# Hybrid S5 state-space and causal attention block with squared-ReLU feed-forward

A Trainium2 kernel in Tile, and a series of changes to it. Each change is traced through the code, then its result is given.

The kernel runs one block over 256 tokens of width 1024: an S5 state-space branch and a causal attention branch from one normalised input, gated, merged and projected, then a squared-ReLU feed-forward. Weights stream through three `w_raw` slots, are split into high and low float32r parts by Scalar and Vector, and TensorE sums three products per tile into the `ps_acc` banks, or for `ff1` into `aux` slots. Every `piece` call makes one `bg.run` call, which advances the S5 and attention generators between weight matmuls: calls 1 to 4 belong to the ssm chunk, 5 to 8 to k, 9 to 12 to q, 13 to 16 to v and 17 to 32 to the gates. Under `tc.manual_schedule()` the order in which these generators issue work is the order of each engine's queue. The generators share the four `aux` PSUM slots, and data dependencies on tiles order the engines against each other.

## The inputs

The reference program's inputs, by name, type and shape:

~~~text
x: float32 [1, 256, 1024]
g_pre_mix: float32 [1, 1024]
w_in: float32 [1, 1024, 4096]
lam_re: float32 [1, 32, 64]
lam_im: float32 [1, 32, 64]
log_dt: float32 [1, 32]
b_re: float32 [1, 32, 64, 16]
b_im: float32 [1, 32, 64, 16]
c_re: float32 [1, 32, 16, 64]
c_im: float32 [1, 32, 16, 64]
d_skip: float32 [1, 512]
w_glu: float32 [1, 512, 512]
b_glu: float32 [1, 512]
w_branch_a: float32 [1, 512, 1024]
w_branch_b: float32 [1, 512, 1024]
w_out: float32 [1, 1024, 1024]
g_post_mix: float32 [1, 1024]
g_pre_ffn: float32 [1, 1024]
w_ff1: float32 [1, 1024, 4096]
w_ff2: float32 [1, 4096, 1024]
g_post_ffn: float32 [1, 1024]
~~~

## The kernel

This version passes the check below.

~~~python
from contextlib import ExitStack
import numpy as np
import concourse.bass as bass
import concourse.tile as tile
from concourse import mybir
from concourse._compat import with_exitstack
F32 = mybir.dt.float32
F32R = mybir.dt.float32r
I32 = mybir.dt.int32
AF = mybir.ActivationFunctionType
ALU = mybir.AluOpType
AX = mybir.AxisListType
PSUM = bass.MemoryType.PSUM
P = 128
T = 256
D = 1024
KT = D // P
NI = 16
L = 4
NB = T // L
EPS = 1e-6
NEG = -1e30
MAGIC = 12582912.0
TWO_PI = 6.283185307179586
C1 = 6.28125
C2 = 0.0019350051879882812
C3 = 3.019916e-07
C23 = TWO_PI - C1
PI_IN = 3.1415925
HALVES = ((slice(0, 64), slice(0, 16)), (slice(64, 128), slice(16, 32)))
def bcast(t, n):
    return t.unsqueeze(2).to_broadcast([P, t.shape[1], n])
def interleave(*gens):
    gens = list(gens)
    while gens:
        for g in list(gens):
            if next(g, "end") == "end":
                gens.remove(g)
def pair_b(t):
    return t.unsqueeze(1).to_broadcast([P, 2, T])
class Background:
    def __init__(self):
        self.tasks = []
        self.now = 0
    def add(self, gen):
        self.tasks.append([gen, 0])
    def run(self, budget):
        self.now += 1
        for t in list(self.tasks):
            first = True
            while (budget > 0 or first) and t[1] <= self.now:
                first = False
                c = next(t[0], None)
                if c is None:
                    self.tasks.remove(t)
                    break
                if isinstance(c, tuple):
                    t[1] = self.now + c[1]
                else:
                    budget -= c
    def done(self, gen):
        return all(t[0] is not gen for t in self.tasks)
    def finish(self, gen):
        for t in list(self.tasks):
            if t[0] is gen:
                for _ in gen:
                    pass
                self.tasks.remove(t)
@with_exitstack
def tile_hybrid_block(ctx, tc, a, out, taps=None):
    nc = tc.nc
    ctx.enter_context(tc.manual_schedule())
    taps = taps or {}
    def tap(name, t):
        if name in taps:
            nc.sync.dma_start(out=taps[name], in_=t)
    const = ctx.enter_context(tc.tile_pool(name="const", bufs=1))
    wts = ctx.enter_context(tc.tile_pool(name="wts", bufs=1))
    small = ctx.enter_context(tc.tile_pool(name="small", bufs=2))
    ps_acc = ctx.enter_context(tc.tile_pool(name="ps_acc", bufs=4, space=PSUM))
    ps_aux = ctx.enter_context(tc.tile_pool(name="ps_aux", bufs=4, space=PSUM))
    def acc():
        t = ps_acc.tile([P, 2, T], F32, name="acc")
        return t
    def aux(shape=(P, 2, T)):
        t = ps_aux.tile(list(shape), F32, name="aux", tag="aux")
        return t
    W_IN = ("ssm", "k", "q", "v", "ga0", "ga1", "gb0", "gb1")
    srcs = {n: a["w_in"][c] for c, n in enumerate(W_IN)}
    srcs.update(glu=a["w_glu"], ba0=a["w_ba"][0], ba1=a["w_ba"][1], bb0=a["w_bb"][0], bb1=a["w_bb"][1],
                wo0=a["w_out"][0], wo1=a["w_out"][1])
    G = 8
    for g in range(G):
        srcs["ff1_%d" % g] = a["w_ff1"][g]
        srcs["ff2_%d" % g] = a["w_ff2"][g]
    order = list(W_IN) + ["bb0", "glu", "bb1", "ba0", "ba1", "wo0", "wo1", "ff1_0"]
    for g in range(1, G):
        order += ["ff1_%d" % g, "ff2_%d" % (g - 1)]
    order.append("ff2_%d" % (G - 1))
    pieces = []
    for n in order:
        flat = srcs[n].rearrange("p k n -> p (k n)")
        pieces += [flat[:, c:c + 1024] for c in range(0, flat.shape[1], 1024)]
    RAW, HL, BUDGET = 3, 5, 1.6
    raws, hls = [], []
    bg = Background()
    state = {"i": 0}
    def load(upto):
        while len(raws) < min(upto, len(pieces)):
            j = len(raws)
            raw = wts.tile([P, 1024], F32, name="w_raw", bufs=RAW)
            raws.append(raw)
            for c in ((0, 512), (512, 1024)) if j == 0 else ((0, 1024),):
                nc.sync.dma_start(out=raw[:, c[0]:c[1]], in_=pieces[j][:, c[0]:c[1]])
    def split_piece(upto):
        while len(hls) < min(upto, len(pieces)):
            j = len(hls)
            load(j + 1)
            hi, lo = hl_tiles()
            nc.scalar.activation(hi, raws[j], AF.Copy)
            nc.vector.tensor_sub(lo, raws[j], hi.bitcast(F32))
            load(j + 1 + RAW)
    def hl_tiles():
        hi = wts.tile([P, 1024], F32R, name="w_hi", bufs=HL)
        lo = wts.tile([P, 1024], F32R, name="w_lo", bufs=HL)
        hls.append((hi, lo))
        return hi, lo
    def split_half(j, h):
        hi, lo = hl_tiles() if h == 0 else hls[j]
        cs = slice(512 * h, 512 * h + 512)
        nc.scalar.activation(hi[:, cs], raws[j][:, cs], AF.Copy)
        nc.vector.tensor_sub(lo[:, cs], raws[j][:, cs], hi[:, cs].bitcast(F32))
    def piece(budget=BUDGET, ahead=3):
        i = state["i"]
        state["i"] += 1
        split_piece(i + 1 + ahead)
        bg.run(budget)
        return hls[i]
    def three(o, wh, wl, xh, xl, start, stop):
        nc.tensor.matmul(o, lhsT=wh, rhs=xh, start=start, stop=False)
        nc.tensor.matmul(o, lhsT=wh, rhs=xl, start=False, stop=False)
        nc.tensor.matmul(o, lhsT=wl, rhs=xh, start=False, stop=stop)
    def chunk(kts, xh, xl, get=acc, budget=BUDGET, tail=False):
        ps = [get(), get()]
        for kp in range(kts // 2):
            hi, lo = piece(budget)
            last = kp == kts // 2 - 1
            km = ([(k2, m) for m in range(4) for k2 in range(2)] if tail and last
                  else [(k2, m) for k2 in range(2) for m in range(4)])
            for k2, m in km:
                kt = 2 * kp + k2
                ws = slice(512 * k2 + P * m, 512 * k2 + P * m + P)
                three(ps[m // 2][:, m % 2, :], hi[:, ws], lo[:, ws], xh[:, kt, :], xl[:, kt, :],
                      start=(kt == 0 and m % 2 == 0), stop=(kt == kts - 1 and m % 2 == 1))
        return ps
    spar = const.tile([P, 3, NI], F32, name="spar")
    cols = const.tile([P, 36], F32, name="cols")
    shp = const.tile([P, 448], F32, name="shp")
    dsk = const.tile([32, NI, 32], F32, name="dsk")
    nc.scalar.dma_start(out=cols, in_=a["cols"])
    nc.scalar.dma_start(out=spar, in_=a["spar"])
    nc.gpsimd.dma_start(out=shp, in_=a["shp"])
    nc.gpsimd.dma_start(out=dsk, in_=a["dskip"])
    g_pre, g_post, g_pre_f, g_post_f = (cols[:, 8 * i:8 * i + 8] for i in range(4))
    b_glu = cols[:, 32:36]
    ident = shp[:, 0:128]
    mask = shp[:, 128:384]
    aidx = shp[:, 384:448]
    ones = const.tile([P, 2], F32, name="ones")
    nc.vector.memset(ones, 1.0)
    mhalf = const.tile([P, 2], F32, name="mhalf")
    nc.vector.memset(mhalf, -0.5)
    half_pi = const.tile([P, 1], F32, name="half_pi")
    nc.vector.memset(half_pi, 1.5707963267948966)
    warm = const.tile([P, 1], F32, name="warm")
    nc.scalar.activation(warm, half_pi, AF.Sin)
    def add_sums(ss, sq, first, last):
        for tt in range(2):
            nc.tensor.matmul(ss[:, tt:tt + 1], lhsT=sq[:, tt * P:(tt + 1) * P], rhs=ones[:, 0:1],
                             start=(first and tt == 0), stop=(last and tt == 1))
    def rstd_col(ss):
        ms = small.tile([P, 2], F32, name="ms")
        nc.vector.tensor_scalar(ms, ss, 1.0 / D, EPS, op0=ALU.mult, op1=ALU.add)
        rc = small.tile([P, 2], F32, name="rc", bufs=1)
        nc.gpsimd.tensor_tensor(rc, ms, mhalf, op=ALU.pow)
        return rc
    def rstd_rows(rc):
        pb = aux()
        for tt in range(2):
            nc.tensor.matmul(pb[:, 0, tt * P:(tt + 1) * P], lhsT=rc[:, tt:tt + 1].to_broadcast([P, P]),
                             rhs=ident, start=(tt == 0), stop=(tt == 1))
        return pb[:, 0, :]
    def split(hi, lo, src):
        nc.scalar.activation(hi, src, AF.Copy)
        nc.vector.tensor_sub(lo, src, hi.bitcast(F32))
    gates = ctx.enter_context(tc.tile_pool(name="gates", bufs=1))
    sg = [gates.tile([P, KT, T], F32, name="sg%d" % i) for i in range(2)]
    phase1 = ExitStack()
    qkv = phase1.enter_context(tc.tile_pool(name="qkv", bufs=1))
    qT = qkv.tile([P, 4, T], F32, name="qT")
    kT = qkv.tile([P, 4, T], F32, name="kT")
    v_tok = qkv.tile([P, 2, 512], F32, name="v_tok")
    u = qkv.tile([P, 4, L, NB], F32, name="u", tag="uv")
    xh = qkv.tile([P, KT, T], F32R, name="xh")
    xl = qkv.tile([P, KT, T], F32R, name="xl")
    att = Attention(nc, phase1.enter_context(tc.tile_pool(name="att", bufs=1)), mask, ident, aux)
    s5_pool = ExitStack()
    sp = s5_pool.enter_context(tc.tile_pool(name="s5", bufs=1))
    s5 = S5(nc, sp, aux, ident, aidx, half_pi, dsk, tap)
    s5.load(a["bc"])
    xT = sp.tile([P, KT, T], F32, name="xT", tag="Tl")
    nc.sync.dma_start(out=xT[:, 0, :], in_=a["x"][:, 0, :])
    load(1)
    nc.sync.dma_start(out=xT[:, 1, :], in_=a["x"][:, 1, :])
    for j in range(1, 4):
        nc.sync.dma_start(out=xT[:, 2 * j:2 * j + 2, :], in_=a["x"][:, 2 * j:2 * j + 2, :])
        load(j + 1 if j < 3 else 3)
    xw = sp.tile([P, 2, 2, T], F32, name="xw", tag="tA")
    xsum = xw[:, 0]
    def x_tile(kt):
        nc.scalar.activation(xh[:, kt, :], xT[:, kt, :], AF.Copy, scale=g_pre[:, kt:kt + 1])
        nc.vector.scalar_tensor_tensor(xl[:, kt, :], in0=xT[:, kt, :], scalar=g_pre[:, kt:kt + 1],
                                       in1=xh[:, kt, :].bitcast(F32), op0=ALU.mult, op1=ALU.subtract)
    def x_square(j):
        sq = xw[:, 1] if j else xsum
        x2 = xT[:, 2 * j:2 * j + 2, :]
        nc.gpsimd.tensor_tensor(sq, x2, x2, op=ALU.mult)
        if j:
            nc.gpsimd.tensor_tensor(xsum, xsum, sq, op=ALU.add)
    x_tile(0)
    split_half(0, 0)
    x_tile(1)
    split_half(0, 1)
    for j in range(4):
        x_square(j)
        s5.zero(j)
        if 0 < j < 3:
            x_tile(2 * j)
            x_tile(2 * j + 1)
            split_piece(j + 1)
        if j == 1:
            s5.exp_dt(spar)
    s5.angles()
    x_tile(6)
    x_tile(7)
    def x_norm():
        yield "lag", 3
        ss = aux((P, 2))
        for m in range(2):
            add_sums(ss, xsum[:, m, :], first=(m == 0), last=(m == 1))
        state["rs_c"] = rstd_col(ss)
        yield 0.1
    rs_b = small.tile([P, T], F32, name="rs_b", tag="rs_b", bufs=1)
    xn_task = x_norm()
    bg.add(xn_task)
    yv = {}
    def s5_first():
        s5.sines()
        yield "lag", 2
        s5.powers()
        yield "lag", 1
        yield from s5.matrices(sp.tile([P, 2, NI, 32], F32, name="B0", tag="Tl"))
        yield from s5.rotation(0)
    first_task = s5_first()
    bg.add(first_task)
    ps = chunk(KT, xh, xl)
    bg.finish(xn_task)
    rs_c = state["rs_c"]
    nc.scalar.activation(rs_b, rstd_rows(rs_c), AF.Copy)
    for m in range(4):
        nc.vector.tensor_tensor(u[:, m].rearrange("p b a -> p a b"),
                                ps[m // 2][:, m % 2, :].rearrange("p (a b) -> p a b", b=L),
                                rs_b.rearrange("p (a b) -> p a b", b=L), op=ALU.mult)
    tap("u", u)
    def s5_rest():
        for q in range(4):
            for be in range(4):
                nc.sync.dma_start(out=s5.U4[32 * be:32 * be + 32, q::4, :],
                                  in_=u[32 * q:32 * q + 32, :, 3 - be, :])
                if be % 2 and q < 2:
                    yield "lag", 1
        while not bg.done(first_task):
            yield "lag", 1
        yield from s5.transposes()
        yield from s5.states(0)
        yield from s5.rotation(1)
        yield from s5.local()
        yield from s5.outputs(0)
        yield from s5.states(1)
        yield from s5.outputs(1)
        yv["v"] = v = qkv.tile([P, 4, L, NB], F32, name="v", tag="uv")
        for b in range(4):
            for q in range(4):
                eng = nc.sync if q % 2 else nc.scalar
                eng.dma_start(out=v[32 * q:32 * q + 32, :, b, :], in_=s5.y[32 * b:32 * b + 32, q::4, :])
            yield 1.0
    s5_task = s5_rest()
    bg.add(s5_task)
    def evac(dst, ps):
        for j in range(2):
            nc.vector.tensor_tensor(dst[:, 2 * j:2 * j + 2, :], ps[j], pair_b(rs_b), op=ALU.mult)
    evac(kT, chunk(KT, xh, xl))
    evac(qT, chunk(KT, xh, xl))
    att_task = att.run(qT, kT, v_tok)
    bg.add(att_task)
    pv = [acc(), acc()]
    pvf = [t.rearrange("p a b -> p (a b)") for t in pv]
    for kp in range(4):
        hi, lo = piece()
        for k2 in range(2):
            kt = 2 * kp + k2
            ws = slice(512 * k2, 512 * k2 + 512)
            for tt in range(2):
                ts = slice(tt * P, tt * P + P)
                nc.tensor.matmul(pvf[tt], lhsT=xh[:, kt, ts], rhs=hi[:, ws], start=(kt == 0), stop=False)
                nc.tensor.matmul(pvf[tt], lhsT=xh[:, kt, ts], rhs=lo[:, ws], start=False, stop=False)
                nc.tensor.matmul(pvf[tt], lhsT=xl[:, kt, ts], rhs=hi[:, ws], start=False, stop=(kt == KT - 1))
    for tt in range(2):
        nc.scalar.activation(v_tok[:, tt, :], pvf[tt], AF.Copy, scale=rs_c[:, tt:tt + 1])
    def gate(g, c):
        ps = chunk(KT, xh, xl)
        for j in range(2):
            s = sg[g][:, 4 * c + 2 * j:4 * c + 2 * j + 2, :]
            nc.vector.tensor_tensor(s, ps[j], pair_b(rs_b), op=ALU.mult)
    def sigmoid(g, c):
        for j in range(2):
            s = sg[g][:, 4 * c + 2 * j:4 * c + 2 * j + 2, :]
            nc.scalar.activation(s, s, AF.Sigmoid)
    for g in range(2):
        for c in range(2):
            gate(g, c)
    bg.finish(s5_task)
    bg.finish(att_task)
    s5_pool.close()
    yb_h, yb_l = att.yb_h, att.yb_l
    v = yv["v"]
    tap("vT", v)
    mid = phase1.enter_context(tc.tile_pool(name="mid", bufs=1))
    v_h = mid.tile([P, 4, T], F32R, name="v_h")
    v_l = mid.tile([P, 4, T], F32R, name="v_l")
    ya_h = mid.tile([P, 4, T], F32R, name="ya_h")
    ya_l = mid.tile([P, 4, T], F32R, name="ya_l")
    mg_h = mid.tile([P, KT, T], F32R, name="mg_h")
    mg_l = mid.tile([P, KT, T], F32R, name="mg_l")
    vf = v.rearrange("p m b a -> p m (b a)")
    for j in range(2):
        js = slice(2 * j, 2 * j + 2)
        split(v_h[:, js, :], v_l[:, js, :], vf[:, js, :])
    def branch_b(c):
        pb = chunk(4, yb_h, yb_l)
        for j in range(2):
            s = sg[1][:, 4 * c + 2 * j:4 * c + 2 * j + 2, :]
            nc.vector.tensor_tensor(s, pb[j], s, op=ALU.mult)
    sigmoid(1, 0)
    branch_b(0)
    sigmoid(1, 1)
    ps = chunk(4, v_h, v_l)
    sigmoid(0, 0)
    sigmoid(0, 1)
    for m in range(4):
        sgl = mid.tile([P, L, NB], F32, name="sgl", bufs=2)
        nc.scalar.activation(sgl.rearrange("p b a -> p (b a)"), ps[m // 2][:, m % 2, :], AF.Sigmoid,
                             bias=b_glu[:, m:m + 1])
        nc.vector.tensor_tensor(sgl, sgl, v[:, m], op=ALU.mult)
        split(ya_h[:, m, :].rearrange("p (a b) -> p b a", b=L),
              ya_l[:, m, :].rearrange("p (a b) -> p b a", b=L), sgl)
    branch_b(1)
    for c in range(2):
        pa = chunk(4, ya_h, ya_l)
        for j in range(2):
            ms = slice(4 * c + 2 * j, 4 * c + 2 * j + 2)
            nc.vector.tensor_tensor(sg[0][:, ms, :], pa[j], sg[0][:, ms, :], op=ALU.mult)
            nc.vector.tensor_tensor(sg[0][:, ms, :], sg[0][:, ms, :], sg[1][:, ms, :], op=ALU.add)
            split(mg_h[:, ms, :], mg_l[:, ms, :], sg[0][:, ms, :])
    mix = sg[1]
    msum = small.tile([P, T], F32, name="msum", bufs=1)
    def square_sums(ss, m, src, dst, g, n=8):
        sq = small.tile([P, T], F32, name="sq1", bufs=3)
        nc.scalar.activation(sq, src, AF.Square)
        if dst is not None:
            nc.scalar.activation(dst, src, AF.Copy, scale=g[:, m:m + 1])
        if m == 0:
            nc.gpsimd.tensor_copy(msum, sq)
        elif m < 6:
            nc.gpsimd.tensor_tensor(msum, msum, sq, op=ALU.add)
        else:
            if m == 6:
                add_sums(ss, msum, first=True, last=False)
            add_sums(ss, sq, first=False, last=(m == 7))
    ss = None
    for c in range(2):
        ps = chunk(KT, mg_h, mg_l, tail=(c == 1))
        if c == 1:
            ss = aux((P, 2))
        for m in range(4):
            square_sums(ss, 4 * c + m, ps[m // 2][:, m % 2, :], mix[:, 4 * c + m, :], g_post)
    rm = rstd_rows(rstd_col(ss))
    phase1.close()
    ffn = ctx.enter_context(tc.tile_pool(name="ffn", bufs=1))
    xres = ffn.tile([P, KT, T], F32, name="xres")
    nc.sync.dma_start(out=xres, in_=a["x"])
    hf = ffn.tile([P, KT, T], F32, name="hf")
    h_h = ffn.tile([P, KT, T], F32R, name="h_h")
    h_l = ffn.tile([P, KT, T], F32R, name="h_l")
    for m in range(KT):
        nc.vector.tensor_tensor(mix[:, m, :], mix[:, m, :], rm, op=ALU.mult)
        eng = nc.gpsimd if m % 2 else nc.vector
        eng.tensor_tensor(hf[:, m, :], mix[:, m, :], xres[:, m, :], op=ALU.add)
        nc.scalar.activation(h_h[:, m, :], hf[:, m, :], AF.Copy, scale=g_pre_f[:, m:m + 1])
        nc.vector.scalar_tensor_tensor(h_l[:, m, :], in0=hf[:, m, :], scalar=g_pre_f[:, m:m + 1],
                                       in1=h_h[:, m, :].bitcast(F32), op0=ALU.mult, op1=ALU.subtract)
    po = [acc() for _ in range(4)]
    rh_b = small.tile([P, T], F32, name="rh_b", tag="rs_b", bufs=1)
    def ff1(g):
        ps = chunk(KT, h_h, h_l, get=aux)
        if g == 0:
            ss = aux((P, 2))
            for m in range(KT):
                square_sums(ss, m, hf[:, m, :], None, None)
            nc.scalar.activation(rh_b, rstd_rows(rstd_col(ss)), AF.Copy)
        f_h = ffn.tile([P, 4, T], F32R, name="f_h", bufs=2)
        f_l = ffn.tile([P, 4, T], F32R, name="f_l", bufs=2)
        for j in range(2):
            js = slice(2 * j, 2 * j + 2)
            r = ffn.tile([P, 2, T], F32, name="r", bufs=2)
            nc.vector.scalar_tensor_tensor(r, in0=ps[j], scalar=0.0, in1=pair_b(rh_b),
                                           op0=ALU.max, op1=ALU.mult)
            nc.scalar.activation(f_h[:, js, :], r, AF.Square)
            nc.gpsimd.tensor_tensor(r, r, r, op=ALU.mult)
            nc.vector.tensor_sub(f_l[:, js, :], r, f_h[:, js, :].bitcast(F32))
        return f_h, f_l
    def ff2(g, f_h, f_l):
        last = g == G - 1
        ws = [piece() for _ in range(4)] if last else None
        for k, m in ([(k, m) for m in range(8) for k in range(4)] if last
                     else [(k, m) for k in range(4) for m in range(8)]):
            if not last and m == 0:
                hi, lo = piece()
            elif last:
                hi, lo = ws[k]
            s = slice(P * m, P * m + P)
            three(po[m // 2][:, m % 2, :], hi[:, s], lo[:, s], f_h[:, k, :], f_l[:, k, :],
                  start=(g == 0 and k == 0 and m % 2 == 0), stop=(last and k == 3 and m % 2 == 1))
    prev = None
    for g in range(G):
        cur = ff1(g)
        if prev is not None:
            ff2(g - 1, *prev)
        prev = cur
    ff2(G - 1, *prev)
    fg = sg[0]
    ss = aux((P, 2))
    for m in range(KT):
        square_sums(ss, m, po[m // 2][:, m % 2, :], fg[:, m, :], g_post_f)
    rf = rstd_rows(rstd_col(ss))
    for m in range(KT):
        nc.vector.tensor_tensor(fg[:, m, :], fg[:, m, :], rf, op=ALU.mult)
        eng = nc.gpsimd if m % 2 else nc.vector
        eng.tensor_tensor(fg[:, m, :], fg[:, m, :], hf[:, m, :], op=ALU.add)
        if m % 2:
            nc.sync.dma_start(out=out[:, m - 1:m + 1, :], in_=fg[:, m - 1:m + 1, :])
class S5:
    def __init__(self, nc, sp, aux, ident, aidx, half_pi, dsk, tap):
        self.nc, self.sp, self.aux, self.ident, self.aidx, self.tap = nc, sp, aux, ident, aidx, tap
        self.half_pi, self.dsk = half_pi, dsk
        self.U4 = sp.tile([P, NI, NB], F32, name="U4")
        self.bc = sp.tile([P, 4, NI, 16], F32, name="bc", tag="bcy")
        self.B4 = [sp.tile([P, NI, 4, 32], F32, name="B4%d" % j) for j in range(2)]
        self.CA = [sp.tile([P, NI, 5, 32], F32, name="CA%d" % j) for j in range(2)]
        self.cnt = 0
    def zero(self, part):
        self.nc.gpsimd.memset((self.B4 + self.CA)[part], 0.0)
    def load(self, bc):
        self.nc.gpsimd.dma_start(out=self.bc, in_=bc)
    def sm(self, dt=F32):
        self.cnt += 1
        t = self.sp.tile([P, NI], dt, name="sm%d" % self.cnt)
        return t
    def ts(self, o, i, s1, s2, o0, o1):
        self.nc.vector.tensor_scalar(o, i, s1, s2, op0=o0, op1=o1)
    def tt(self, o, x, y, op, eng=None):
        (eng or self.nc.vector).tensor_tensor(o, x, y, op=op)
    def stt(self, o, x, c, y, o0, o1):
        self.nc.vector.scalar_tensor_tensor(o, in0=x, scalar=c, in1=y, op0=o0, op1=o1)
    def exp(self, o, x):
        sm, ts, tt, stt = self.sm, self.ts, self.tt, self.stt
        xc, n, r, p, h, s1, s2 = sm(), sm(), sm(), sm(), sm(), sm(I32), sm(I32)
        yield ts(xc, x, -104.0, 89.0, ALU.max, ALU.min)
        yield ts(n, xc, 1.4426950408889634, MAGIC, ALU.mult, ALU.add)
        yield ts(n, n, MAGIC, None, ALU.subtract, ALU.bypass)
        yield stt(r, n, -0.693359375, xc, ALU.mult, ALU.add)
        yield ts(h, n, 0.5, MAGIC, ALU.mult, ALU.add)
        yield stt(r, n, 2.12194440e-4, r, ALU.mult, ALU.add)
        yield ts(h, h, MAGIC, None, ALU.subtract, ALU.bypass)
        yield ts(p, r, 1.0 / 5040, None, ALU.mult, ALU.bypass)
        yield tt(n, n, h, ALU.subtract)
        yield stt(p, p, 1.0 / 720, r, ALU.add, ALU.mult)
        yield ts(s1, h, 127.0, 8388608.0, ALU.add, ALU.mult)
        yield stt(p, p, 1.0 / 120, r, ALU.add, ALU.mult)
        yield ts(s2, n, 127.0, 8388608.0, ALU.add, ALU.mult)
        for c in (1.0 / 24, 1.0 / 6, 0.5, 1.0):
            yield stt(p, p, c, r, ALU.add, ALU.mult)
        yield stt(o, p, 1.0, s1.bitcast(F32), ALU.add, ALU.mult)
        yield tt(o, o, s2.bitcast(F32), ALU.mult)
    def exp_dt(self, spar):
        self.lr, self.li, ldt = spar[:, 0, :], spar[:, 1, :], spar[:, 2, :]
        self.den, t0 = self.sm(), self.sm()
        self.dt = self.sm()
        def den():
            yield self.tt(self.den, self.lr, self.lr, ALU.mult)
            yield self.tt(t0, self.li, self.li, ALU.mult)
            yield self.tt(self.den, self.den, t0, ALU.add)
            yield self.nc.vector.reciprocal(self.den, self.den)
        interleave(self.exp(self.dt, ldt), den())
    def angles(self):
        sm, ts, tt, stt = self.sm, self.ts, self.tt, self.stt
        x, th, k, self.ph, self.mag = sm(), sm(), sm(), sm(), sm()
        psi, kk, self.hi, self.lo, self.r4 = sm(), sm(), sm(), sm(), sm()
        ph, hi = self.ph, self.hi
        def reduce():
            yield ts(k, th, 1.0 / TWO_PI, MAGIC, ALU.mult, ALU.add)
            yield ts(k, k, MAGIC, None, ALU.subtract, ALU.bypass)
            yield stt(ph, k, -C1, th, ALU.mult, ALU.add)
            yield stt(ph, k, -C2, ph, ALU.mult, ALU.add)
            yield stt(ph, k, -C3, ph, ALU.mult, ALU.add)
            yield ts(ph, ph, PI_IN, -PI_IN, ALU.min, ALU.max)
            yield ts(kk, ph, 4.0 / TWO_PI, MAGIC, ALU.mult, ALU.add)
            yield ts(kk, kk, MAGIC, None, ALU.subtract, ALU.bypass)
            yield ts(psi, ph, 4.0, None, ALU.mult, ALU.bypass)
            yield stt(psi, kk, -C1, psi, ALU.mult, ALU.add)
            yield stt(psi, kk, -C23, psi, ALU.mult, ALU.add)
            yield ts(hi, psi, 12288.0, None, ALU.add, ALU.bypass)
            yield ts(hi, hi, 12288.0, None, ALU.subtract, ALU.bypass)
            yield tt(self.lo, psi, hi, ALU.subtract)
        tt(th, self.li, self.dt, ALU.mult)
        tt(x, self.lr, self.dt, ALU.mult)
        interleave(reduce(), self.exp(self.mag, x))
        tt(self.r4, self.mag, self.mag, ALU.mult)
        tt(self.r4, self.r4, self.r4, ALU.mult)
    def sines(self):
        nc, sm = self.nc, self.sm
        self.sh, self.ch, ab = sm(), sm(), sm()
        nc.scalar.activation(self.sh, self.ph, AF.Sin, scale=0.5)
        nc.scalar.activation(ab, self.ph, AF.Abs)
        nc.scalar.activation(self.ch, ab, AF.Sin, scale=-0.5, bias=self.half_pi)
    def powers(self):
        sm, ts, tt, stt = self.sm, self.ts, self.tt, self.stt
        self.are = are = self.sp.tile([P, 5, NI], F32, name="are")
        self.aim = aim = self.sp.tile([P, 5, NI], F32, name="aim")
        cs, sn = sm(), sm()
        nr, t0, t1, cre, cim = sm(), sm(), sm(), sm(), sm()
        lr, li, den = self.lr, self.li, self.den
        stt(cs, self.sh, -2.0, self.sh, ALU.mult, ALU.mult)
        stt(sn, self.sh, 2.0, self.ch, ALU.mult, ALU.mult)
        stt(are[:, 1], cs, 1.0, self.mag, ALU.add, ALU.mult)
        tt(aim[:, 1], self.mag, sn, ALU.mult)
        def coef():
            yield ts(nr, are[:, 1], -1.0, None, ALU.add, ALU.bypass)
            yield tt(t1, aim[:, 1], li, ALU.mult)
            yield tt(cre, nr, lr, ALU.mult)
            yield tt(cim, aim[:, 1], lr, ALU.mult)
            yield tt(cre, cre, t1, ALU.add)
            yield tt(t0, nr, li, ALU.mult)
            yield tt(cre, cre, den, ALU.mult)
            yield tt(cim, cim, t0, ALU.subtract)
            yield tt(cim, cim, den, ALU.mult)
        def power(d):
            x0, x1 = d // 2, d - d // 2
            t2, t3, t4, t5 = sm(), sm(), sm(), sm()
            yield tt(t2, are[:, x0], are[:, x1], ALU.mult)
            yield tt(t3, aim[:, x0], aim[:, x1], ALU.mult)
            yield tt(t4, are[:, x0], aim[:, x1], ALU.mult)
            yield tt(t5, aim[:, x0], are[:, x1], ALU.mult)
            yield tt(are[:, d], t2, t3, ALU.subtract)
            yield tt(aim[:, d], t4, t5, ALU.add)
        interleave(coef(), power(2))
        interleave(power(3), power(4))
        self.cre, self.cim = cre, cim
    def matrices(self, B0):
        nc, sp, tt = self.nc, self.sp, self.tt
        G = nc.gpsimd
        are, aim, cre, cim, B4, CA = self.are, self.aim, self.cre, self.cim, self.B4, self.CA
        br, bi, cr, ci = (self.bc[:, j] for j in range(4))
        w1 = sp.tile([P, 4, NI, 16], F32, name="w1", tag="tC")
        bbr, bbi, p0, p1 = (w1[:, j] for j in range(4))
        for d, x, y, op in ((bbr, br, bi, ALU.subtract), (bbi, bi, br, ALU.add)):
            tt(p0, x, bcast(cre, 16), ALU.mult, G)
            tt(p1, y, bcast(cim, 16), ALU.mult, G)
            tt(d, p0, p1, op, G)
        nci = ci
        nc.scalar.activation(nci, ci, AF.Copy, scale=-1.0)
        for pp, cc in HALVES:
            for j, src in ((0, cr), (1, nci)):
                nc.scalar.activation(CA[j][pp, :, 0, cc], src[pp], AF.Copy)
        yield "lag", 2
        self.B0 = [B0[:, j] for j in range(2)]
        for j, src in ((0, bbr), (1, bbi)):
            for pp, cc in HALVES:
                nc.scalar.activation(B4[j][pp, :, 0, cc], src[pp], AF.Copy)
            nc.scalar.activation(self.B0[j], B4[j][:, :, 0, :], AF.Copy)
        for be in (1, 2, 3):
            for j, x, y, op in ((0, bbr, bbi, ALU.subtract), (1, bbi, bbr, ALU.add)):
                tt(p0, x, bcast(are[:, be], 16), ALU.mult, G)
                tt(p1, y, bcast(aim[:, be], 16), ALU.mult, G)
                for pp, cc in HALVES:
                    tt(B4[j][pp, :, be, cc], p0[pp], p1[pp], op, G)
        for d in (1, 2, 3, 4):
            for j, x, y, op in ((0, are, aim, ALU.add), (1, aim, are, ALU.subtract)):
                tt(p0, cr, bcast(x[:, d], 16), ALU.mult, G)
                tt(p1, nci, bcast(y[:, d], 16), ALU.mult, G)
                for pp, cc in HALVES:
                    if j:
                        tt(CA[1][pp, :, d, cc], p1[pp], p0[pp], op, G)
                    else:
                        tt(CA[0][pp, :, d, cc], p0[pp], p1[pp], op, G)
    def transposes(self):
        nc, B4 = self.nc, self.B4
        self.y = self.sp.tile([P, NI, NB], F32, name="y", tag="bcy")
        self.B4T = B4T = [t.rearrange("p i b c -> p i (b c)") for t in B4]
        for i4 in range(4):
            for j in range(2):
                tp = self.aux((P, 4, P))
                for i in range(4):
                    nc.tensor.transpose(tp[:, i, :], B4T[j][:, 4 * i4 + i, :], self.ident)
                nc.scalar.activation(B4T[j][:, 4 * i4:4 * i4 + 4, :], tp, AF.Copy)
            yield 0.6
        self.tap("B4T0", B4T[0])
    def local(self):
        nc, CA = self.nc, self.CA
        pt = self.aux((P, 4, P))
        for ct in range(4):
            for j in range(3):
                for q in range(4):
                    ii = 4 * ct + q
                    o = pt[32 * q:32 * q + 32, ct, :]
                    if j < 2:
                        nc.tensor.matmul(o, lhsT=self.B0[j][:, ii, :],
                                         rhs=CA[j][:, ii, 0:4, :].rearrange("p d c -> p (d c)"),
                                         start=(ct == 0 and j == 0), stop=False)
                    else:
                        nc.tensor.matmul(o[:, 0:32], lhsT=self.ident[0:32, 0:32], rhs=self.dsk[:, ii, :],
                                         start=False, stop=(ct == 3))
        self.Tl = Tl = self.sp.tile([P, NI, 4, 32], F32, name="Tl", tag="Tl")
        nc.vector.memset(Tl, 0.0)
        yield "lag", 1
        pt4 = pt.rearrange("p t (d c) -> p t d c", c=32)
        for q in range(4):
            for be in range(4):
                nc.scalar.activation(Tl[32 * be:32 * be + 32, q::4, 3 - be:4, :],
                                     pt4[32 * q:32 * q + 32, :, 0:1 + be, :], AF.Copy)
            yield 0.5
    def rotation(self, hf):
        nc, sp, ts = self.nc, self.sp, self.ts
        V, G = nc.vector, nc.gpsimd
        H = NI // 2
        hi, lo, r4 = (t[:, hf * H:hf * H + H] for t in (self.hi, self.lo, self.r4))
        ab3 = self.aidx.unsqueeze(1).to_broadcast([P, H, NB])
        Er, Ei, R = (sp.tile([P, H, NB], F32, name=n) for n in ("Er", "Ei", "R"))
        self.E = Er, Ei, R
        wA = sp.tile([P, 2, H, NB], F32, name="wA", tag="tA")
        wB = sp.tile([P, 2, H, NB], F32, name="wB", tag="tB")
        ang, rnd, alo = wA[:, 0], wA[:, 1], wB[:, 0]
        V.tensor_tensor(alo, ab3, bcast(lo, NB), op=ALU.mult)
        V.tensor_tensor(ang, ab3, bcast(hi, NB), op=ALU.mult)
        yield 1.2
        V.tensor_tensor(rnd, ang, alo, op=ALU.add)
        ts(rnd, rnd, 1.0 / TWO_PI, MAGIC, ALU.mult, ALU.add)
        ts(rnd, rnd, MAGIC, None, ALU.subtract, ALU.bypass)
        yield 1.2
        V.scalar_tensor_tensor(ang, in0=rnd, scalar=-C1, in1=ang, op0=ALU.mult, op1=ALU.add)
        V.scalar_tensor_tensor(ang, in0=rnd, scalar=-C23, in1=ang, op0=ALU.mult, op1=ALU.add)
        yield 1.2
        V.tensor_tensor(ang, ang, alo, op=ALU.add)
        ts(ang, ang, PI_IN, -PI_IN, ALU.min, ALU.max)
        V.memset(R, 0.0)
        V.tensor_copy(R[:, :, 1:], bcast(r4, NB - 1))
        yield "lag", 1
        nc.scalar.activation(Ei, ang, AF.Sin)
        nc.scalar.activation(ang, ang, AF.Abs)
        nc.scalar.activation(Er, ang, AF.Sin, scale=-1.0, bias=self.half_pi)
        yield 0.1
    def states(self, hf):
        nc, sp, aux, U4 = self.nc, self.sp, self.aux, self.U4
        V = nc.vector
        G = nc.gpsimd if hf else nc.vector
        H = NI // 2
        S = [aux((P, H, NB)), aux((P, H, NB))]
        for j in range(2):
            for i in range(H):
                nc.tensor.matmul(S[j][:, i, :], lhsT=self.B4T[j][:, hf * H + i, :], rhs=U4[:, hf * H + i, :],
                                 start=(i == 0), stop=(i == H - 1))
        yield "lag", 1
        er, ei, R = self.E
        wt, pt, zt = (sp.tile([P, 2, H, NB], F32, name="wpz" + n, tag="t" + n) for n in "ABC")
        w, p, z = ([t[:, j] for j in range(2)] for t in (wt, pt, zt))
        V.tensor_tensor(w[0], S[0], er, op=ALU.mult)
        V.tensor_tensor(p[0], S[1], ei, op=ALU.mult)
        G.tensor_tensor(w[0], w[0], p[0], op=ALU.add)
        yield 1.2 if hf else 1.8
        V.tensor_tensor(w[1], S[1], er, op=ALU.mult)
        V.tensor_tensor(p[1], S[0], ei, op=ALU.mult)
        G.tensor_tensor(w[1], w[1], p[1], op=ALU.subtract)
        yield ("lag", 1) if hf else 1.8
        for j in range(2):
            V.tensor_tensor_scan(z[j].rearrange("p i a -> p (i a)"), R.rearrange("p i a -> p (i a)"),
                                 w[j].rearrange("p i a -> p (i a)"), 0.0, op0=ALU.mult, op1=ALU.add)
        yield 1.3
        self.X = X = [sp.tile([P, H, NB + 1], F32, name="X%d" % j) for j in range(2)]
        for j in range(2):
            V.memset(X[j][:, :, 0:1], 0.0)
        V.tensor_tensor(w[0], z[0], er, op=ALU.mult)
        V.tensor_tensor(p[0], z[1], ei, op=ALU.mult)
        G.tensor_tensor(X[0][:, :, 1:], w[0], p[0], op=ALU.subtract)
        yield 1.2 if hf else 1.8
        V.tensor_tensor(w[1], z[1], er, op=ALU.mult)
        V.tensor_tensor(p[1], z[0], ei, op=ALU.mult)
        G.tensor_tensor(X[1][:, :, 1:], w[1], p[1], op=ALU.add)
        yield ("lag", 2) if hf else 1.8
        self.tap("X%d" % hf, X[0])
    def outputs(self, hf):
        nc, CA, U4 = self.nc, self.CA, self.U4
        H = NI // 2
        py = self.aux((P, H, NB))
        for i in range(H):
            ii = hf * H + i
            nc.tensor.matmul(py[:, i, :], lhsT=self.Tl[:, ii].rearrange("p b c -> p (b c)"), rhs=U4[:, ii, :],
                             start=(i == 0), stop=False)
        for i in range(H):
            ii = hf * H + i
            for j in range(2):
                nc.tensor.matmul(py[:, i, :], lhsT=CA[j][:, ii, 1:5, :].rearrange("p d c -> p (d c)"),
                                 rhs=self.X[j][:, i, 0:NB], start=False, stop=(i == H - 1 and j == 1))
        nc.scalar.activation(self.y[:, hf * H:hf * H + H, :], py, AF.Gelu_apprx_tanh)
        yield 0.3
class Attention:
    def __init__(self, nc, pool, mask, ident, aux):
        self.nc, self.pool, self.aux, self.ident = nc, pool, aux, ident
        self.mask = (mask[:, P:2 * P], mask)
        self.prob = [pool.tile([P, 4, n], F32, name="prob%d" % i) for i, n in enumerate((P, T))]
        self.pT0 = pool.tile([P, 4, T], F32, name="pT0")
        self.pT1 = pool.tile([P, 4, P], F32, name="pT1")
        self.mx = [pool.tile([P, 4], F32, name="mx%d" % i) for i in range(2)]
        self.sm = [pool.tile([P, 4], F32, name="sm%d" % i) for i in range(2)]
        self.yb_h = pool.tile([P, 4, T], F32R, name="yb_h")
        self.yb_l = pool.tile([P, 4, T], F32R, name="yb_l")
    def scores(self, g, qt):
        nc, n = self.nc, (P, T)[qt]
        sc = [self.aux((P, 2, n)), self.aux((P, 2, n))]
        for e in range(2):
            for par in range(2):
                rows = slice(64 * par, 64 * par + 64)
                nc.tensor.matmul(sc[par][:, e, :], lhsT=self.qT[rows, 2 * g + e, qt * P:qt * P + P],
                                 rhs=self.kT[rows, 2 * g + e, 0:n], start=(e == 0), stop=(e == 1))
        return sc
    def mask_max(self, qt, sc):
        for h in range(4):
            self.nc.vector.tensor_tensor_reduce(
                out=self.prob[qt][:, h, :], in0=sc[h % 2][:, h // 2, :], in1=self.mask[qt], scale=-0.125,
                scalar=3e38, op0=ALU.add, op1=ALU.min, accum_out=self.mx[qt][:, h:h + 1])
    def exp(self, qt):
        for h in range(4):
            p = self.prob[qt][:, h, :]
            self.nc.scalar.activation(p, p, AF.Exp, scale=-1.0, bias=self.mx[qt][:, h:h + 1],
                                      accum_out=self.sm[qt][:, h:h + 1])
    def norm(self, qt):
        self.nc.vector.reciprocal(self.sm[qt], self.sm[qt])
        for h in range(4):
            p = self.prob[qt][:, h, :]
            self.nc.scalar.activation(p, p, AF.Copy, scale=self.sm[qt][:, h:h + 1])
    def transposes(self):
        nc, (p0, p1) = self.nc, self.prob
        for f in range(2):
            tp = self.aux((P, 2, T))
            for e in range(2):
                h = 2 * f + e
                nc.tensor.transpose(tp[:, e, 0:P], p0[:, h, :], self.ident)
                nc.tensor.transpose(tp[:, e, P:T], p1[:, h, 0:P], self.ident)
            nc.scalar.activation(self.pT0[:, 2 * f:2 * f + 2, :], tp, AF.Copy)
        tp = self.aux((P, 4, P))
        for h in range(4):
            nc.tensor.transpose(tp[:, h, :], p1[:, h, P:T], self.ident)
        nc.scalar.activation(self.pT1, tp, AF.Copy)
    def values(self, g, v_tok):
        nc = self.nc
        yp = self.aux((P, 2, T))
        for e in range(2):
            for kt, pT, qs in ((0, self.pT0, slice(0, T)), (1, self.pT1, slice(P, T))):
                for par in range(2):
                    h = 2 * e + par
                    hc = slice(64 * (4 * g + h), 64 * (4 * g + h) + 64)
                    nc.tensor.matmul(yp[64 * par:64 * par + 64, e, qs], lhsT=v_tok[:, kt, hc], rhs=pT[:, h, :],
                                     start=(e == 0 and kt == 0), stop=(e == 1 and kt == 1))
        gs = slice(2 * g, 2 * g + 2)
        nc.scalar.activation(self.yb_h[:, gs, :], yp, AF.Copy)
        nc.vector.tensor_sub(self.yb_l[:, gs, :], yp, self.yb_h[:, gs, :].bitcast(F32))
    def run(self, qT, kT, v_tok):
        self.qT, self.kT = qT, kT
        yield "lag", 1
        for g in range(2):
            sc = self.scores(g, 0)
            yield "lag", 1
            self.mask_max(0, sc)
            if g:
                self.values(g - 1, v_tok)
            sc = self.scores(g, 1)
            yield "lag", 1
            self.exp(0)
            self.mask_max(1, sc)
            yield "lag", 1
            self.norm(0)
            self.exp(1)
            yield "lag", 1
            self.norm(1)
            yield "lag", 1
            self.transposes()
        yield "lag", 1
        self.values(1, v_tok)
def _layout(i):
    f = {k: np.asarray(v)[0] for k, v in i.items()}
    def kxn(w, n):
        k, c = w.shape
        return np.ascontiguousarray(w.reshape(k // P, P, c // n, n).transpose(2, 1, 0, 3))
    def col(v):
        return v.reshape(-1, P).T
    def states(b):
        return b.reshape(NI, P, *b.shape[2:]).swapaxes(0, 1)
    w_in = kxn(f["w_in"], 512)[[0, 2, 1, 3, 4, 5, 6, 7]]
    ldt = np.repeat(f["log_dt"][:, None], 64, axis=1)
    spar = np.stack([states(f["lam_re"]), states(f["lam_im"]), states(ldt)], axis=1)
    bc = np.stack([states(f["b_re"]), states(f["b_im"]),
                   states(f["c_re"].swapaxes(1, 2)), states(f["c_im"].swapaxes(1, 2))], axis=1)
    dskip = np.zeros((32, NI, 32), np.float32)
    for c in range(32):
        dskip[c, :, c] = f["d_skip"].reshape(NI, 32)[:, c]
    shp = np.zeros((P, 448), np.float32)
    shp[:, 0:128] = np.eye(P)
    shp[:, 256:384] = np.where(np.arange(P)[None, :] <= np.arange(P)[:, None], 0.0, NEG)
    shp[:, 384:448] = np.arange(NB)[None, :]
    return {
        "x": np.ascontiguousarray(f["x"].T.reshape(KT, P, T).swapaxes(0, 1)),
        "cols": np.ascontiguousarray(np.concatenate(
            [col(f[k]) for k in ("g_pre_mix", "g_post_mix", "g_pre_ffn", "g_post_ffn", "b_glu")], axis=1)),
        "shp": shp,
        "spar": np.ascontiguousarray(spar),
        "bc": np.ascontiguousarray(bc),
        "dskip": dskip,
        "w_in": w_in,
        "w_glu": kxn(f["w_glu"], 512)[0],
        "w_ba": kxn(f["w_branch_a"], 512),
        "w_bb": kxn(f["w_branch_b"], 512),
        "w_out": kxn(f["w_out"], 512),
        "w_ff1": kxn(f["w_ff1"], 512),
        "w_ff2": np.ascontiguousarray(f["w_ff2"].reshape(8, 4, P, D).swapaxes(1, 2)),
    }
def kernel(**inputs):
    import concourse.bacc as _bacc
    from concourse.bass_utils import run_bass_kernel_spmd as _run
    arrays = {"in_%s_dram" % k: v for k, v in _layout(inputs).items()}
    nc = _bacc.Bacc("TRN2", target_bir_lowering=False, num_devices=1)
    aps = {k[3:-5]: nc.dram_tensor(k, v.shape, mybir.dt.from_np(v.dtype), kind="ExternalInput").ap()
           for k, v in arrays.items()}
    out = nc.dram_tensor("out_0_dram", (P, KT, T), F32, kind="ExternalOutput").ap()
    with tile.TileContext(nc) as tc:
        tile_hybrid_block(tc, aps, out)
    r = _run(nc, [arrays], core_ids=[0])
    got = np.asarray(r.results[0]["out_0_dram"])
    return np.ascontiguousarray(got.swapaxes(0, 1).reshape(D, T).T)[None]
~~~

## The check

Each version is built for the chip and then run in the instruction-level simulator with its race detector on. The run must end, and the outputs must be finite and agree with the reference within bounds. A version can fail by a data race (a PSUM bank conflict among them), a semaphore race, a deadlock, NaN or inf, wrong values, a read of memory that it has not written, or a refusal by the build. The simulator fills memory that was never written with NaN and refuses most reads of bytes that still belong to an earlier tile. Tile gives a tile its slot at its first write; tiles of one tag take their slots in the order in which the code first writes them, while other ready work may be reordered; a deadlock over slots is found when the kernel is built.

## Change 1, to the kernel above

~~~diff
--- before.py
+++ after.py
@@ -47,9 +47,7 @@
     def run(self, budget):
         self.now += 1
         for t in list(self.tasks):
-            first = True
-            while (budget > 0 or first) and t[1] <= self.now:
-                first = False
+            while budget > 0 and t[1] <= self.now:
                 c = next(t[0], None)
                 if c is None:
                     self.tasks.remove(t)
@@ -58,8 +56,6 @@
                     t[1] = self.now + c[1]
                 else:
                     budget -= c
-    def done(self, gen):
-        return all(t[0] is not gen for t in self.tasks)
     def finish(self, gen):
         for t in list(self.tasks):
             if t[0] is gen:
@@ -259,7 +255,7 @@
         yield "lag", 2
         s5.powers()
         yield "lag", 1
-        yield from s5.matrices(sp.tile([P, 2, NI, 32], F32, name="B0", tag="Tl"))
+        s5.matrices()
         yield from s5.rotation(0)
     first_task = s5_first()
     bg.add(first_task)
@@ -273,15 +269,15 @@
                                 rs_b.rearrange("p (a b) -> p a b", b=L), op=ALU.mult)
     tap("u", u)
     def s5_rest():
+        bg.finish(first_task)
         for q in range(4):
             for be in range(4):
                 nc.sync.dma_start(out=s5.U4[32 * be:32 * be + 32, q::4, :],
                                   in_=u[32 * q:32 * q + 32, :, 3 - be, :])
                 if be % 2 and q < 2:
                     yield "lag", 1
-        while not bg.done(first_task):
-            yield "lag", 1
-        yield from s5.transposes()
+        yield "lag", 1
+        yield from s5.transposes(qkv.tile([P, 2, NI, 32], F32, name="B0", tag="uv"))
         yield from s5.states(0)
         yield from s5.rotation(1)
         yield from s5.local()
@@ -576,7 +572,7 @@
         interleave(coef(), power(2))
         interleave(power(3), power(4))
         self.cre, self.cim = cre, cim
-    def matrices(self, B0):
+    def matrices(self):
         nc, sp, tt = self.nc, self.sp, self.tt
         G = nc.gpsimd
         are, aim, cre, cim, B4, CA = self.are, self.aim, self.cre, self.cim, self.B4, self.CA
@@ -587,23 +583,14 @@
             tt(p0, x, bcast(cre, 16), ALU.mult, G)
             tt(p1, y, bcast(cim, 16), ALU.mult, G)
             tt(d, p0, p1, op, G)
-        nci = ci
-        nc.scalar.activation(nci, ci, AF.Copy, scale=-1.0)
-        for pp, cc in HALVES:
-            for j, src in ((0, cr), (1, nci)):
-                nc.scalar.activation(CA[j][pp, :, 0, cc], src[pp], AF.Copy)
-        yield "lag", 2
-        self.B0 = [B0[:, j] for j in range(2)]
-        for j, src in ((0, bbr), (1, bbi)):
-            for pp, cc in HALVES:
-                nc.scalar.activation(B4[j][pp, :, 0, cc], src[pp], AF.Copy)
-            nc.scalar.activation(self.B0[j], B4[j][:, :, 0, :], AF.Copy)
         for be in (1, 2, 3):
             for j, x, y, op in ((0, bbr, bbi, ALU.subtract), (1, bbi, bbr, ALU.add)):
                 tt(p0, x, bcast(are[:, be], 16), ALU.mult, G)
                 tt(p1, y, bcast(aim[:, be], 16), ALU.mult, G)
                 for pp, cc in HALVES:
                     tt(B4[j][pp, :, be, cc], p0[pp], p1[pp], op, G)
+        nci = ci
+        nc.scalar.activation(nci, ci, AF.Copy, scale=-1.0)
         for d in (1, 2, 3, 4):
             for j, x, y, op in ((0, are, aim, ALU.add), (1, aim, are, ALU.subtract)):
                 tt(p0, cr, bcast(x[:, d], 16), ALU.mult, G)
@@ -613,9 +600,17 @@
                         tt(CA[1][pp, :, d, cc], p1[pp], p0[pp], op, G)
                     else:
                         tt(CA[0][pp, :, d, cc], p0[pp], p1[pp], op, G)
-    def transposes(self):
-        nc, B4 = self.nc, self.B4
+        self.first = (bbr, bbi, cr, nci)
+    def transposes(self, B0):
+        nc, B4, CA = self.nc, self.B4, self.CA
+        for t, src in zip((B4[0], B4[1], CA[0], CA[1]), self.first):
+            for pp, cc in HALVES:
+                nc.scalar.activation(t[pp, :, 0, cc], src[pp], AF.Copy)
+        self.B0 = [B0[:, j] for j in range(2)]
+        for j in range(2):
+            nc.scalar.activation(self.B0[j], B4[j][:, :, 0, :], AF.Copy)
         self.y = self.sp.tile([P, NI, NB], F32, name="y", tag="bcy")
+        yield "lag", 1
         self.B4T = B4T = [t.rearrange("p i b c -> p i (b c)") for t in B4]
         for i4 in range(4):
             for j in range(2):
@@ -627,6 +622,8 @@
         self.tap("B4T0", B4T[0])
     def local(self):
         nc, CA = self.nc, self.CA
+        self.Tl = Tl = self.sp.tile([P, NI, 4, 32], F32, name="Tl", tag="Tl")
+        nc.gpsimd.memset(Tl, 0.0)
         pt = self.aux((P, 4, P))
         for ct in range(4):
             for j in range(3):
~~~

The change spends background budget strictly, makes `matrices` a plain call, drains `first_task` inside `s5_rest`, moves the first-block copies and `B0` into `transposes` under tag `uv`, and adds an early `Tl` in `local`. Two things are to be checked: whether `B0` holds the `uv` slot only between the last read of `u` and the first write of `v`, and whether the `self.first` views stay intact until `transposes` reads them.

With no taps given, `u` is read only by the sixteen `U4` transfers of `s5_rest`, all issued before `s5.transposes` is entered. The Scalar copies into `self.B0[j]` are the first write of `B0`, so the single `uv` slot is handed over on transfers already queued. `B0` is read by the 32 matmuls of `local` with `lhsT=self.B0[j][:, ii, :]`. `v` is first written after `outputs(1)`, later in the same generator. The slot therefore goes `u`, `B0`, `v`, each 4 KiB per partition.

`bbr` and `bbi` are parts 0 and 1 of `w1`, tag `tC`; later products go to parts 2 and 3. The next `tC` tile is `zt`, first written by the scans of `states(0)`, after `transposes`. `cr` and `nci` lie in `bc`, and the next `bcy` tile, `y`, is first written by the Gelu of `outputs(0)`. Call 4 of `bg.run` issues all of `matrices`, and `bg.finish(first_task)` in call 5 the end of `rotation(0)`, both before the copies in call 10, so the four views are complete and intact. The early `Tl` has one accessor, its gpsimd memset, so the second `Tl` waits for nothing else.

Verdict: it passes the check.

Result: the version passed the check.

## Change 2, on top of change 1

~~~diff
--- before.py
+++ after.py
@@ -368,9 +368,10 @@
             nc.vector.tensor_tensor(sg[0][:, ms, :], pa[j], sg[0][:, ms, :], op=ALU.mult)
             nc.vector.tensor_tensor(sg[0][:, ms, :], sg[0][:, ms, :], sg[1][:, ms, :], op=ALU.add)
             split(mg_h[:, ms, :], mg_l[:, ms, :], sg[0][:, ms, :])
-    mix = sg[1]
+    mix, xres = sg[1], sg[0]
+    nc.sync.dma_start(out=xres, in_=a["x"])
     msum = small.tile([P, T], F32, name="msum", bufs=1)
-    def square_sums(ss, m, src, dst, g, n=8):
+    def square_sums(ss, m, src, dst, g):
         sq = small.tile([P, T], F32, name="sq1", bufs=3)
         nc.scalar.activation(sq, src, AF.Square)
         if dst is not None:
@@ -393,8 +394,6 @@
     rm = rstd_rows(rstd_col(ss))
     phase1.close()
     ffn = ctx.enter_context(tc.tile_pool(name="ffn", bufs=1))
-    xres = ffn.tile([P, KT, T], F32, name="xres")
-    nc.sync.dma_start(out=xres, in_=a["x"])
     hf = ffn.tile([P, KT, T], F32, name="hf")
     h_h = ffn.tile([P, KT, T], F32R, name="h_h")
     h_l = ffn.tile([P, KT, T], F32R, name="h_l")
@@ -637,8 +636,6 @@
                     else:
                         nc.tensor.matmul(o[:, 0:32], lhsT=self.ident[0:32, 0:32], rhs=self.dsk[:, ii, :],
                                          start=False, stop=(ct == 3))
-        self.Tl = Tl = self.sp.tile([P, NI, 4, 32], F32, name="Tl", tag="Tl")
-        nc.vector.memset(Tl, 0.0)
         yield "lag", 1
         pt4 = pt.rearrange("p t (d c) -> p t d c", c=32)
         for q in range(4):
@@ -796,9 +793,9 @@
         for g in range(2):
             sc = self.scores(g, 0)
             yield "lag", 1
-            self.mask_max(0, sc)
             if g:
                 self.values(g - 1, v_tok)
+            self.mask_max(0, sc)
             sc = self.scores(g, 1)
             yield "lag", 1
             self.exp(0)
~~~

The change loads `xres` into `sg[0]` before the output projection, removes the second `Tl` allocation and memset in `local`, drops an unused parameter, and issues `values` before `mask_max(0, sc)`. Two things are to be checked: whether every read of `sg[0]` as merged data precedes the `xres` load and every read of `xres` precedes the `fg` writes, and whether `yp` can get an `aux` slot while `sc` is unread.

The last readers of merged `sg[0]` are the Scalar copy and Vector subtraction of `split(mg_h[:, ms, :], mg_l[:, ms, :], sg[0][:, ms, :])`, issued before the `xres` transfer, which waits on them. Those splits need weight pieces whose loads stand ahead of that transfer on the sync queue, so no circle forms. The eight additions into `hf` read `xres` before the final `square_sums` first writes `fg`. The residual of the last stage is `hf`, so `xres` is not needed again.

`states(1)` issues its two `S` tiles in call 21 of `bg.run`, and call 22 issues all four products that read them. `s5_task` spends the whole budget in calls 26 and 27 and ends in call 28. Only then does the attention task issue `transposes` and `scores` for `g = 1`. In call 29 the two `sc` tiles hold 2 of 4 `aux` slots, and the earlier tiles have their Scalar reads queued. `yp` takes one of those slots without needing `mask_max`.

The remaining `Tl` is memset whole before its copies.

Verdict: it passes the check.

Result: the version passed the check.

## Change 3, on top of change 1

~~~diff
--- before.py
+++ after.py
@@ -637,8 +637,6 @@
                     else:
                         nc.tensor.matmul(o[:, 0:32], lhsT=self.ident[0:32, 0:32], rhs=self.dsk[:, ii, :],
                                          start=False, stop=(ct == 3))
-        self.Tl = Tl = self.sp.tile([P, NI, 4, 32], F32, name="Tl", tag="Tl")
-        nc.vector.memset(Tl, 0.0)
         yield "lag", 1
         pt4 = pt.rearrange("p t (d c) -> p t d c", c=32)
         for q in range(4):
@@ -796,9 +794,9 @@
         for g in range(2):
             sc = self.scores(g, 0)
             yield "lag", 1
-            self.mask_max(0, sc)
             if g:
                 self.values(g - 1, v_tok)
+            self.mask_max(0, sc)
             sc = self.scores(g, 1)
             yield "lag", 1
             self.exp(0)
~~~

The change removes the second `Tl` allocation and its vector memset from `local`, leaving the earlier gpsimd memset, and issues `values(g - 1, v_tok)` before `mask_max(0, sc)` in `Attention.run`. Two things are to be checked: whether `yp` can get an `aux` slot without waiting on a read queued behind its own evacuation, and whether the remaining `Tl` is fully zeroed before the copies from `pt4` and the reads in `outputs`.

In the version it starts from, `bg.run` steps a task only while `budget > 0`, and `s5_task` stands ahead of the attention task. `states(1)` issues its two `S` tiles in call 21, and call 22 issues all four products that read them. `outputs(1)` and the `v` transfers spend the budget of calls 26 and 27, and `s5_task` ends in call 28. That call issues attention's `transposes`, whose three `tp` tiles each have a Scalar copy queued, and then `scores` for `g = 1`. In call 29 the two `sc` tiles hold 2 of 4 `aux` slots. `yp` takes a slot freed by work already queued; its matmuls and the `tensor_sub` need nothing from `mask_max`, which follows.

`nc.gpsimd.memset(Tl, 0.0)` now opens `local` and covers the whole `[P, NI, 4, 32]` tile. Its slot comes from `xT`, last read before the first chunk. The sixteen Scalar copies from `pt4` write the same tile and are ordered after the memset. `outputs` reads `self.Tl[:, ii]` only after `local` ends, so each unfilled block is zero, not stale.

Verdict: it passes the check.

Result: the version passed the check.

## Change 4, to the kernel above

~~~diff
--- before.py
+++ after.py
@@ -58,8 +58,6 @@
                     t[1] = self.now + c[1]
                 else:
                     budget -= c
-    def done(self, gen):
-        return all(t[0] is not gen for t in self.tasks)
     def finish(self, gen):
         for t in list(self.tasks):
             if t[0] is gen:
@@ -279,8 +277,7 @@
                                   in_=u[32 * q:32 * q + 32, :, 3 - be, :])
                 if be % 2 and q < 2:
                     yield "lag", 1
-        while not bg.done(first_task):
-            yield "lag", 1
+        yield "lag", 1
         yield from s5.transposes()
         yield from s5.states(0)
         yield from s5.rotation(1)
@@ -799,9 +796,9 @@
         for g in range(2):
             sc = self.scores(g, 0)
             yield "lag", 1
-            self.mask_max(0, sc)
             if g:
                 self.values(g - 1, v_tok)
+            self.mask_max(0, sc)
             sc = self.scores(g, 1)
             yield "lag", 1
             self.exp(0)
~~~

The change deletes `Background.done`, replaces the polling loop in `s5_rest` with a single lag, and issues `values(g - 1, v_tok)` before `mask_max(0, sc)` in `Attention.run`. Two things are to be checked: whether the lags alone place all of `first_task`'s writes to `B4`, `CA` and `E` before `transposes` and `states(0)`, and whether `yp` can get an `aux` slot while `sc` still awaits `mask_max`.

`first_task` is due in call 6 of `bg.run`, where it issues the rest of `matrices` and two steps of `rotation(0)`; call 7 brings the third and fourth steps and call 8 the end. `s5_task` lags once in each of calls 5 to 8, issues its last transfers in call 9 and lags to call 10 for `transposes`. `states(0)` follows in call 11, so `B4`, `CA` and `E` are in place.

The S5 costs then put the `Tl` copies in call 19, where the attention task, given one step by `first`, issues `scores` for `g = 1`: two `aux` tiles. Call 20 issues `outputs(0)`, whose `py` is freed by its Gelu, and the two `S` tiles of `states(1)`, then lags. Those four tiles fill all 4 slots.

`values` is next, and its first matmul waits for a slot for `yp`. The `sc` reads in `mask_max` and the `S` reads of call 21 are Vector instructions behind the `tensor_sub` on `yp`, in a strict FIFO queue (the Trainium skill, "PSUM — Partial Sum Buffer"). No slot can be released. Scalar waits at the `yb_h` copy, so later splits stop and the 3 `w_raw` slots stay full.

Verdict: it deadlocks.

Result: the version deadlocked.

~~~text
DeadlockException: Deadlock detected!
Tile w_raw_1336 (needed by I-1337, InstDMACopy from kernel.py::112) is waiting for a slot of tag 'w_raw' (without tag= or offset=, a tile's tag is its name) of pool 'wts' (bufs=3); all of that tag's slots are held by w_raw_1078, w_raw_1167, w_raw_1237.
Tile aux_1283 (needed by I-1284, InstMatmult from kernel.py::788) is waiting for a slot of tag 'aux' (without tag= or offset=, a tile's tag is its name) of pool 'ps_aux' (bufs=4); all of that tag's slots are held by aux_1203, aux_1204, aux_1265, aux_1266.
If the tiles on a line above must be live at the same time, raise bufs= for their tag or give some of them another tag.
  line 860, in kernel: with tile.TileContext(nc) as tc:
~~~

## Change 5, to the kernel above

~~~diff
--- before.py
+++ after.py
@@ -58,8 +58,6 @@
                     t[1] = self.now + c[1]
                 else:
                     budget -= c
-    def done(self, gen):
-        return all(t[0] is not gen for t in self.tasks)
     def finish(self, gen):
         for t in list(self.tasks):
             if t[0] is gen:
@@ -273,14 +271,14 @@
                                 rs_b.rearrange("p (a b) -> p a b", b=L), op=ALU.mult)
     tap("u", u)
     def s5_rest():
+        bg.finish(first_task)
         for q in range(4):
             for be in range(4):
                 nc.sync.dma_start(out=s5.U4[32 * be:32 * be + 32, q::4, :],
                                   in_=u[32 * q:32 * q + 32, :, 3 - be, :])
                 if be % 2 and q < 2:
                     yield "lag", 1
-        while not bg.done(first_task):
-            yield "lag", 1
+        yield "lag", 1
         yield from s5.transposes()
         yield from s5.states(0)
         yield from s5.rotation(1)
~~~

The change deletes `Background.done` and has `s5_rest` call `bg.finish(first_task)` before its `U4` transfers, with a single lag in place of the polling loop. Two things are to be checked: whether draining `first_task` from inside `bg.run` leaves the task list consistent and its remaining steps in order, and whether the drained writes to tags `Tl`, `tA` and `tB` need only slots whose releases are already issued.

In call 5 of `bg.run` the copied list is `first_task`, then `s5_task`. `first_task` is due in call 6 and is passed over; `s5_task` starts, and `bg.finish` exhausts the suspended generator and removes its entry. The loop walks the copy and is already beyond that entry, so no task is skipped or resumed twice. Lags are ignored, but the statements keep their order.

The drained part begins after the first `yield` of `matrices`. `B0` takes `Tl` from `xT`, whose last readers, `x_tile(7)` and `x_square(3)`, precede the first chunk. `wA` takes `tA` from `xw`, whose reads in `add_sums` were issued in call 4. `wB` is the first tile of `tB`. No slot waits on later work.

The lag also puts the two `S` tiles of `states(1)` in call 20, beside two unread `sc` tiles: 4 of 4 `aux` slots. There `mask_max(0, sc)` is still issued ahead of `values`. It reads both `sc` tiles without needing `yp`, so `yp` gets a slot.

Verdict: it passes the check.

Result: the version passed the check.
